# A change to a kernel

A Trainium2 kernel in raw Bass. Each change is traced through the code before it is run; then its result is given, and at the end why.

## The inputs

From the reference program:

~~~python
D_MODEL = 1024
BATCH = 1
SEQ = 512
DEPTH = 1
CHUNK = 64
N_PREV_CHUNKS = 8
HEAD_DIM = 64
N_HEADS_A = 8
REL_CLIP = 128
N_HEADS_B = 8
N_KV_B = 2
N_IDX_HEADS = 8
IDX_DIM = 64
TOPK_MAX = 256
Q_BLOCK = 128
ROPE_THETA = 500000.0
ROT_DIM = HEAD_DIM // 4
D_FF = 2816
EPS = 1e-6
WIDTH_A = N_HEADS_A * HEAD_DIM
WIDTH_B = N_HEADS_B * HEAD_DIM
WIDTH_KV_B = N_KV_B * HEAD_DIM
SPLIT_SIZES = (WIDTH_A, WIDTH_A, WIDTH_A,
               WIDTH_B, WIDTH_KV_B, WIDTH_KV_B,
               N_IDX_HEADS * IDX_DIM, IDX_DIM,
               N_IDX_HEADS,
               D_MODEL, D_MODEL)
D_IN = sum(SPLIT_SIZES)
N_MIXERS = 2
SB_HEADS = 16
SB_HEAD_DIM = D_MODEL // SB_HEADS
LRU_WIDTH = D_MODEL
LRU_BLOCKS = 16
LRU_BLOCK_W = LRU_WIDTH // LRU_BLOCKS
LRU_C = 8.0
CONV_W = 4
NORM_EPS = 1e-6
_drawn_inputs = setup_inputs
def setup_inputs(seed=0):
    out = dict(first_inputs(seed))
    for name, value in second_inputs(seed + 1).items():
        if name != "x":
            out[name + "_2"] = value
    return out
def setup_inputs(seed=0):
    import zlib
    import numpy as np
    out = dict(_drawn_inputs(seed))
    spreads = {}
    factors = {'n1_g': 4.362,
     'n2_g': 4.548,
     'rel_bias': 4.402,
     'n3_g': 6.512,
     'l0_ff1_norm_2': 6.249,
     'l0_mix_norm_2': 4.459,
     'l0_sb_q_norm_2': 8.0,
     'l0_sb_k_norm_2': 8.0,
     'l0_ff2_norm_2': 8.0}
    for name, (base, spread) in spreads.items():
        noise = np.random.default_rng([zlib.crc32(name.encode()), seed]).standard_normal(out[name].shape)
        drawn = base * np.exp(spread * noise) if base else spread * noise
        out[name] = __import__('jax').numpy.asarray(drawn.astype(out[name].dtype))
    for name, factor in factors.items():
        out[name] = (out[name] * factor).astype(out[name].dtype)
    return out
~~~

## The kernel

This version passes the check below. Parts that the changes do not touch are left out, as marked.

~~~python
import itertools
from contextlib import ExitStack
import numpy as np
import concourse.bass as bass
from concourse import mybir
F32, F32R, BF16 = mybir.dt.float32, mybir.dt.float32r, mybir.dt.bfloat16
ACT, ALU = mybir.ActivationFunctionType, mybir.AluOpType
P = 128
TOK = 512
D = 1024
DT = D // P
FT = 2816 // P
QT = TOK // P
HD = 64
# ... lines 15 to 19 left out
NSLOT = 4
# ... lines 21 to 23 left out
UK = 8
DOWN = [(0, 8), (8, 16), (16, FT)]
UP_UNITS, DOWN_UNITS = 2 * FT, len(DOWN) * DT
PROJ_UNITS, GATE_UNITS, QKV_UNITS, OUT_UNITS = 23, 3 * DT, 3 * DT, DT
PAIRS = SB_HEADS // 2
FFN_UNITS = UP_UNITS + DOWN_UNITS
# ... lines 30 to 39 left out
FFN_BASE = [U_FFN1, U_FFN2, U_FFN3, U_FFN4]
# ... lines 41 to 51 left out
ROPE = [n for n, (what, _) in enumerate(PROJ) if what in (KI, QI, KB, QB)]
VALUES = [n for n, (what, _) in enumerate(PROJ) if what in (VA, VB)]
# ... lines 54 to 89 left out
def parts(m):
    at = 0
    for n, (br, i, c) in enumerate(STEPS[m]):
        yield FIRST[m] + n, br, i, c, slice(at, at + P * (i + 1))
# ... lines 94 to 117 left out
def build(nc, ctx, weights, consts, consts_b, ropes, rel, gain_cols, head_gains, x, out):
# ... lines 119 to 134 left out
    X = place("x_sb", [P, DT, TOK])
# ... lines 136 to 138 left out
    w_hi = [place(f"w_hi{s}", [P, UK, P], F32R) for s in range(NSLOT)]
    w_lo = [place(f"w_lo{s}", [P, UK, P], F32R) for s in range(NSLOT)]
# ... lines 141 to 151 left out
    h_hi = place("h_hi", [P, FT, TOK], F32R, at)
    h_lo = place("h_lo", [P, FT, TOK], F32R, at)
    scratch = place("scratch", [P, 7, TOK], F32, at)
    sum_hi.append(place("sum2_hi", [P, TOK], F32R, [region + 2 * FT * TOK * 4 + 2 * TOK * 4]))
    sum_lo.append(place("sum2_lo", [P, TOK], F32R, [region + 2 * FT * TOK * 4]))
    at = [region]
    first_squares = place("first_squares", [P, DT, TOK], F32, at)
    to_round = place("to_round", [P, P], F32, at)
    zeros = place("zeros", [P, TOK], BF16, at)
    at = [region]
    qa = place("qa", [P, 2, TOK], F32, at)
    ka = place("ka", [P, 2, TOK], F32, at)
    va = place("va", [P, 2, QT, P], F32, at)
    bias = place("bias", [P, HEADS, TOK], F32, at)
    rope = place("rope", [P, 2, TOK], F32, at)
    qb = place("qb", [P, 4, TOK], F32, at)
    kb = place("kb", [P, TOK], F32, at)
    vb = place("vb", [P, QT, P], F32, at)
    mask = [place(f"mask{i}", [P, P * (i + 1)], F32, at) for i in range(QT)]
    at = [region + 25 * TOK * 4]
    p_t = [place("p_t", [P, 2, TOK], F32, at), scratch[:, 4:6, :]]
    v_flat = place("v_flat", [P, TOK], F32, at)
    o_hi = [place("oa_hi", [P, 4, TOK], F32R, at)]
    o_lo = [place("oa_lo", [P, 4, TOK], F32R, at)]
    over_ob = [at[0]]
    o_hi += [place("ob_hi", [P, 4, TOK], F32R, at)]
    o_lo += [place("ob_lo", [P, 4, TOK], F32R, at)]
    assert at[0] <= region + 2 * FT * TOK * 4
    p_all = place("p_all", [P, 2, QT, TOK], F32, [over_ob[0]])
    qi = place("qi", [P, 4, TOK], F32, over_ob)
    ki = place("ki", [P, TOK], F32, over_ob)
    at = [region]
    gates = place("gates", [P, 2 * DT, TOK], F32, at)
    at = [region + 12 * TOK * 4]
    m_hi = place("m_hi", [P, DT, TOK], F32R, at)
    m_lo = place("m_lo", [P, DT, TOK], F32R, at)
    def gate(j):
        return gates[:, (j + 12) % 16, :]
    wide = [P * (i + 1) for i in range(QT)]
    col = [wide[3] + wide[2], wide[3] + wide[2] + wide[0], wide[3], 0]
    long = [TOK - P * j for j in range(QT)]
    row = [0, long[0], long[0] + long[1] + long[3], long[0] + long[1]]
    turned = 3 * TOK
    SBW = sum(wide)
    at = [region]
    sb_q = [place(f"sb_q_{part}", [P, TOK], F32R, at) for part in ("hi", "lo")]
    sb_k = [place(f"sb_k_{part}", [P, TOK], F32R, at) for part in ("hi", "lo")]
    q_both = [place(f"q_both_{a}", [P, TOK], F32R, at) for a in range(2)]
    k_twice = [[place(f"k_{part}_twice_{a}", [P, TOK], F32R, at) for part in ("hi", "lo")] for a in range(2)]
    sb_v = place("sb_v", [P, QT, P], F32, at)
    so_hi = place("so_hi", [P, DT, TOK], F32R, at)
    so_lo = place("so_lo", [P, DT, TOK], F32R, at)
    sb_e = place("sb_e", [P, SBW], F32, at)
    sb_s = place("sb_s", [P, SBW], F32, at)
    sb_w = [place(f"sb_w_{a}", [P, SBW], F32, at) for a in range(2)]
    goes_on = place("goes_on", [P, SBW], F32, at)
    qk_sq = [[place(f"q_sq_{part}", [P, TOK], F32R, at) for part in ("hi", "lo")]]
    assert at[0] <= region + 2 * FT * TOK * 4
    at = [region + 2 * FT * TOK * 4 + 2 * TOK * 4]
# ... lines 211 to 217 stand in the diff
        tables_scaled plain_made rope_sined rope_cosed rope_turned rope_added
        wi_made ki_twice wt_turned wt_copied v_made v_turned v_copied
        idx_done relu_done idx_added score_ready top_found top_taken mask_ready bias_ready
        s_done s_biased p_made inv_made p_normed p_turned pt_copied pv_done o_hi_done
        o_lo_done gate_in gate_sig branch_gated merged m_hi_done m_lo_done
        qk_made qk_sq_done qk_sq_hi qk_sq_split qk_ms qk_ln qk_inv qk_normed qk_hi qk_split sv_made sv_turned sv_copied first_k goes_on_made
        z_done abs_done e_done l_done sp_done sums_done lw_done
        w_done w_turned w_copied sb_pv so_hi_done so_lo_done x_part again_done stored""".split()
    S = {name: ctx.enter_context(nc.semaphore(name)) for name in names}
    raw_landed = [ctx.enter_context(nc.semaphore(f"raw_landed{s}")) for s in range(NSLOT)]
    stacked = [ctx.enter_context(nc.semaphore(f"stacked{a}")) for a in range(2)]
    x_landed = [ctx.enter_context(nc.semaphore(f"x_landed{k}")) for k in range(DT)]
    def evacuated_1(n):
        what, t = PROJ[n]
        if n in ROPE:
            return S["rope_cosed"], ROPE.index(n) + 1
        if n in VALUES:
            return S["v_made"], VALUES.index(n) + 1
        return S["plain_made"], 2 * t + 1 + (what == KA)
    def evacuated_between(n):
        if n < len(PROJ) - PROJ_ALONE:
            return evacuated_1(PROJ_ALONE + n)
        return S["gate_in"], n + PROJ_ALONE - len(PROJ) + 1
    def unit_between(n):
        return U_PROJ + PROJ_ALONE + n
    def evacuated_2(n):
        c, t = STREAM[n]
        return (S["sv_made"], t + 1) if c == 2 else (S["qk_made"], 2 * t + c + 1)
    block = ctx.enter_context(nc.Block())
    @block.sync
    def _(sp):
        def load(u, s):
            sp.dma_start(raw[s][:, :, :], weights[u]).then_inc(raw_landed[s], 16)
        def load_next(turn, s):
            sp.wait_ge(S["lo_done"], NSLOT * turn + (s + 1 - NSLOT))
            load(NSLOT * turn + s, s)
        def load_half(u, second):
            half, landed = (slice(UK // 2, UK), raw_landed[u]) if second else (slice(0, UK // 2), S[f"half_landed_{u}"])
            sp.dma_start(raw[u][:, half, :], weights[u, :, half, :]).then_inc(landed, 16)
        def load_x(k):
            sp.dma_start(X[:, k, :], x[:, k, :]).then_inc(x_landed[k], 16)
        load_half(0, False)
        load_x(0)
        load_half(1, False)
        for k in range(1, UK // 2):
            load_x(k)
        load_half(0, True)
        load_half(1, True)
        for k in range(UK // 2, DT):
            load_x(k)
        load(2, 2)
        sp.dma_start(const[:, :, :], consts[:, 0:2]).then_inc(S["consts_in"], 16)
        sp.dma_start(to_round[:, :], consts[:, 3]).then_inc(S["to_round_in"], 16)
        load(3, 3)
        sp.dma_start(head_gain[:, 0:2], head_gains).then_inc(S["head_gains_in"], 16)
        with sp.Fori(1, U_PROJ // NSLOT) as it:
            for s in range(NSLOT):
                load_next(it, s)
        for n, (what, t) in enumerate(PROJ):
            sp.wait_ge(S["lo_done"], U_PROJ + n + 1 - NSLOT)
            s = (U_PROJ + n) % NSLOT
            sp.dma_start(raw[s][:, :, :], weights[U_PROJ + STORED[what] + t]).then_inc(raw_landed[s], 16)
        for u in range(U_GATE, AGAIN):
            sp.wait_ge(S["lo_done"], u + 1 - NSLOT)
            load(u, u % NSLOT)
        with sp.Fori(AGAIN // NSLOT, U_QKV // NSLOT) as it:
            for s in range(NSLOT):
                load_next(it, s)
        def stack(t):
            order = [(0, 0), (1, 0), (0, 1), (1, 1)] if t == 0 else [(0, 0), (0, 1), (1, 0), (1, 1)]
            for c, a in order:
                part = (sb_q, sb_k)[c]
# ... lines 290 to 293 left out
                rows = slice(HD * a, HD * a + HD)
                for e, ready in ((0, S["qk_hi"]), (1, S["qk_split"])):
                    sp.wait_ge(ready, 2 * t + c + 1)
                    for half in (e,) if c == 0 else (1,) if t == a == 0 else range(2):
                        to = slice(HD * half, HD * half + HD)
                        dst = q_both[a] if c == 0 else k_twice[a][e]
                        sp.dma_start(dst[to, :].bitcast(F32), part[e][rows, :].bitcast(F32)).then_inc(stacked[a], 16)
        for u in range(U_QKV // NSLOT * NSLOT, U_FFN4):
# ... lines 302 to 304 left out
            sp.wait_ge(S["lo_done"], u + 1 - NSLOT)
# ... lines 306 to 316 left out
        with sp.Fori(U_FFN4 // NSLOT, UNITS // NSLOT) as it:
            for s in range(NSLOT):
                sp.wait_ge(S["lo_done"], NSLOT * it + (s + 1 - NSLOT))
                load(NSLOT * it + (s - 1), s)
        for n in range(DT - 1):
            sp.wait_ge(S["x_updated"], DT * FFN_RES[3] + n + 1)
            sp.dma_start(out[:, n, :], X[:, n, :]).then_inc(S["stored"], 16)
        for e in range(2):
            sp.wait_ge(S["x_updated"], DT * FFN_RES[3] + DT + e)
            half = slice(TOK // 2 * e, TOK // 2 * (e + 1))
            sp.dma_start(out[:, DT - 1, half], X[:, DT - 1, half]).then_inc(S["stored"], 16)
        sp.wait_ge(S["stored"], 16 * (DT + 1))
    @block.gpsimd
    def _(pool):
        def rest(turn, s):
            pool.wait_ge(S["hi_done"], NSLOT * turn + (s + 1))
            nc.gpsimd.tensor_tensor(w_lo[s][:, :, :], raw[s][:, :, :], w_hi[s][:, :, :].bitcast(F32),
                                    ALU.subtract).then_inc(S["lo_done"], 1)
        pool.wait_ge(S["lo_done"], NSLOT)
        pool.wait_ge(S["sum_lo_done"], SUMS[S_START])
        with pool.Fori(1, U_QKV // NSLOT) as it:
            for s in range(NSLOT):
                rest(it, s)
# ... lines 340 to 348 left out
        with pool.Fori(U_FFN4 // NSLOT, UNITS // NSLOT) as it:
            for s in range(NSLOT):
                rest(it, s)
# ... lines 352 to 354 left out
    def _(pe):
        def unit(u, s, outs, tiles, before=None, start=True, stop=True, part=None):
            k0, k1 = part or (0, len(tiles))
            if k0 == 0:
                pe.wait_ge(S["lo_done"], u + 1)
            for k in range(k0, k1):
                hi, lo = tiles[k]
                if before:
                    before(k)
                opens = start and (k == 0 or outs[k] != outs[k - 1])
                ends = stop and (k == len(tiles) - 1 or outs[k] != outs[k + 1])
                to = PS[:, outs[k], :]
                pe.matmul(to, w_hi[s][:, k, :], hi, start=opens, stop=False)
                pe.matmul(to, w_hi[s][:, k, :], lo, start=False, stop=False)
                last = pe.matmul(to, w_lo[s][:, k, :], hi, start=False, stop=ends)
            if k1 == len(tiles):
                last.then_inc(S["unit_done"], 1)
# ... lines 372 to 384 left out
            def before(k):
                if k == mean_at(stat):
                    mean_square(stat)
                    if stat == S_FINAL:
                        pe.wait_ge(S["sum_lo_done"], SUMS[stat] + 1)
                        pe.matmul(PS[:, 5, :], mean_all_r[:, :], sum_hi[1][:, :], start=True, stop=False)
                        pe.matmul(PS[:, 5, :], mean_all_r[:, :], sum_lo[1][:, :], start=False, stop=True)\
                          .then_inc(S["ms2_done"], 1)
                pe.wait_ge(S["xn_lo_done"], DT * t + k + 1)
            return before
        def bank_left(residuals, bank):
            at = LAST_BANK.index(bank) if residuals == FFN_RES[3] else DT - 4 + bank
            pe.wait_ge(S["x_updated"], DT * (residuals - 1) + at + 1)
        def first_two():
            for k in range(DT):
                hi, lo = xn[k]
                for u in range(2):
                    if k == 0:
                        pe.wait_ge(S["half_hi_done"], u + 1)
                    elif k == UK // 2:
                        pe.wait_ge(S["lo_done"], u + 1)
                    pe.wait_ge(S["xn_hi_done"], k + 1)
                    pe.matmul(PS[:, u, :], w_hi[u][:, k, :], hi, start=(k == 0), stop=False)
                    if k == 0:
                        pe.wait_ge(S["half_lo_done"], u + 1)
                    pe.matmul(PS[:, u, :], w_lo[u][:, k, :], hi, start=False, stop=False)
                    pe.wait_ge(S["xn_lo_done"], k + 1)
                    last = pe.matmul(PS[:, u, :], w_hi[u][:, k, :], lo, start=False, stop=(k == DT - 1))
                    if k == DT - 1:
                        last.then_inc(S["unit_done"], 1)
        def ffn_up(n):
            def tile(F, j, bank=None):
                u = FFN_BASE[n] + 2 * F
                for g in range(2):
                    if n and isinstance(F, int):
                        bank_left(FFN_RES[n], 2 * j + g)
                    unit(u + g, (FFN_BASE[n] + 2 * j + g) % NSLOT, [(2 * j if bank is None else bank) + g] * UK, xn)
            def first_tile():
                waits = first_unit_waits(FFN_INPUT[n], FFN_STAT[n])
                for g, k0, k1 in ((0, 0, UK - 1), (1, 0, 1), (0, UK - 1, UK), (1, 1, UK)):
                    if k0 == 0:
                        bank_left(FFN_RES[n], g)
                    u = FFN_BASE[n] + g
                    unit(u, u % NSLOT, [g] * UK, xn, waits if g == 0 else None, part=(k0, k1))
            def first_mean(k):
                if k == 5:
                    mean_square(S_START)
            if n:
                first_tile()
                tile(1, 1)
            else:
                first_two()
                unit(2, 2, [2] * UK, xn)
                unit(3, 3, [3] * UK, xn, first_mean)
                tile(2, 0, BANK_OF_2)
                pe.wait_ge(S["up_scaled"], 2)
                tile(3, 1)
            with pe.Fori(1 if n else 2, FT // 2) as it:
# ... lines 443 to 449 stand in the diff
                    for c, (k0, k1) in enumerate(kinds):
                        n_u = 4 * len(kinds)
                        at_unit = j * len(kinds) + c
# ... lines 453 to 460 stand in the diff
                    pe.wait_ge(S["h_lo_done"], FT * n + FT - 1)
                if k == FT - 1:
                    pe.wait_ge(S["h_lo_done"], FT * n + FT)
# ... lines 464 to 470 stand in the diff
                pe.wait_ge(S["ki_twice"], 16)
            pe.wait_ge(S["rope_added"], t + 2)
            if p == 1:
                pe.wait_ge(S["wt_copied"], 1)
            if p == 2:
                pe.wait_ge(*evacuated_1(2))
                pe.wait_ge(*evacuated_1(3))
            if p >= 3:
                pe.wait_ge(S["relu_done"], 2 * p - 4)
            for a in range(2):
                rows = slice(HD * a, HD * a + HD)
                pe.matmul(PS[:, index_bank(p) + a, 0:P * (i + 1)], qi[rows, t, P * i:P * (i + 1)],
                          ki[rows, 0:P * (i + 1)], start=True, stop=True).then_inc(S["idx_done"], 1)
        def projection_1():
            order = [(n, k) for n in range(PROJ_ALONE) for k in range(UK)]
            order[UK - 1:UK + 1] = [(1, 0), (0, UK - 1)]
            for n, k in order:
                u = U_PROJ + n
                if k == 0 and n < 4:
                    bank_left(FFN_RES[0] + 1, n)
                elif k == 0:
                    pe.wait_ge(*evacuated_1(n - 4 if n < 6 else n - 2))
                unit(u, u % NSLOT, [alone_bank(n)] * UK, xn, first_unit_waits(T_FFN1, S_FFN1) if n == 0 else None,
                     part=(k, k + 1))
                if (n, k) == (2, 2):
                    pe.wait_ge(S["wi_made"], 1)
                    for i in range(QT):
                        last = pe.transpose(PS[:, 6, 8 * i:8 * i + 8],
                                            scratch[HD:HD + HEADS, 6, P * i:P * (i + 1)],
                                            ident[HD:HD + HEADS, HD:HD + HEADS])
                    last.then_inc(S["wt_turned"], 1)
                for p, at in enumerate(INDEX_AT):
                    if (n, k) == at:
                        index_scores(p)
        def turn_values_1(n):
            v = VALUES.index(n)
            pe.wait_ge(S["v_made"], v + 1)
            for i in range(QT):
                last = pe.transpose(PS[:, 7, P * i:P * (i + 1)], v_flat[:, P * i:P * (i + 1)], ident)
            last.then_inc(S["v_turned"], 1)
        def between(t):
            for g in range(filled(t - 1), filled(t)):
                n, k = divmod(g, UK)
                u = unit_between(n)
                if k == 0 and n >= 2:
                    pe.wait_ge(*evacuated_between(n - 2))
                elif k == 0:
                    pe.wait_ge(*evacuated_1(PROJ_ALONE + n - 2))
                unit(u, u % NSLOT, [2 + n % 2] * UK, xn, part=(k, k + 1))
        def scores(m):
            for n, br, i, c, cols in parts(m):
                q, k = ((qa, ka[:, c % 2, :]), (qb, kb))[br]
                if br == 0 and m % 3 == 0:
                    pe.wait_ge(S["plain_made"], 2 * c + 2)
                if br == 1 and i == 0:
                    pe.wait_ge(S["rope_added"], 7 + (c | 1))
                if m and n == FIRST[m]:
                    pe.wait_ge(S["s_biased"], 2 * n)
                for a in range(2):
                    rows = slice(HD * a, HD * a + HD)
# ... lines 531 to 533 left out
        def turn_weights(n):
            for a in range(2):
# ... lines 536 to 538 left out
                for j in range(width(n) // P):
                    last = pe.transpose(PS[:, 6 + a, P * j:P * (j + 1)],
                                        scratch[:, 2 * (n % 2) + a, P * j:P * (j + 1)], ident)
                last.then_inc(S["p_turned"], 1)
        def weigh_branch_a(c):
# ... lines 544 to 547 left out
            for j in range(QT):
                for a in range(2):
                    d = slice(HD * a, HD * a + HD)
                    last = pe.matmul(PS[d, c % 2, P * j:TOK], va[:, c % 2, j, d], p_all[:, a, j, P * j:TOK],
                                     start=(j == 0), stop=True, skip_group_check=True)
            last.then_inc(S["pv_done"], 1)
        def weigh_values(n):
# ... lines 555 to 561 left out
            both = [(step, *part) for step in (n - 1, n) for part in parts(step)]
            for step, _, br, i, c, part in both:
# ... lines 564 to 567 left out
                for j in range(i + 1):
                    for a in range(2):
                        h = HEADS_OF[br][c][a]
                        cols, to = slice(HD * a, HD * a + HD), slice(HD * (h % 2), HD * (h % 2) + HD)
                        at, turned_at = P * (h // 2), part.start + P * j
                        last = pe.matmul(PS[to, group % 2, at:at + P], vb[:, j, cols],
                                         p_t[step % 2][:, a, turned_at:turned_at + P], start=(j == 0), stop=(j == i))
            last.then_inc(S["pv_done"], 1)
# ... lines 576 to 592 left out
        def merge():
# ... lines 594 to 598 left out
            for n in range(DT):
# ... lines 600 to 602 left out
                unit(u, u % NSLOT, [b] * 4 + [b + 1] * 4, o, last_group if n == 0 else None)
        def mixer_out_1():
            pe.wait_ge(S["gate_in"], 2 * DT)
            pe.wait_ge(S["merged"], DT - 1)
            residual(U_OUT, [(0, DT)], [(m_hi[:, k, :], m_lo[:, k, :]) for k in range(DT)],
                     lambda k: pe.wait_ge(S["m_lo_done"], k + 1), S["x_updated"], DT * MIX_RES[0])
        def project(k0, k1):
            order = [*range(k0, k1)]
            if k0 == 0:
                order[UK - 1:UK + 1] = [UK, UK - 1]
            for g in order:
# ... lines 614 to 616 left out
                unit(U_QKV + n, (U_QKV + n) % NSLOT, [6 + n % 2] * UK, xn,
                     first_unit_waits(T_FFN3, S_FFN3) if n == 0 else None, part=(k, k + 1))
# ... lines 619 to 627 left out
        def turn_values(t):
            pe.wait_ge(S["sv_made"], t + 1)
            pe.wait_ge(S["w_copied"], 2 * t + 1)
            for i in range(QT):
                last = pe.transpose(PS[:, 4, P * i:P * (i + 1)], scratch[:, 6, P * i:P * (i + 1)], ident)
            last.then_inc(S["sv_turned"], 1)
        def stick_scores(h):
# ... lines 635 to 640 left out
            for i in (3, 2, 0, 1):
                for part in k_twice[a]:
                    last = pe.matmul(ps_flat[:, col[i]:col[i] + wide[i]], q_both[a][:, P * i:P * (i + 1)],
                                     part[:, 0:wide[i]], start=(i > 0 and part is k_twice[a][0]),
                                     stop=(part is k_twice[a][1]), skip_group_check=True)
            last.then_inc(S["z_done"], 1)
        def turn_sticks(h, base):
# ... lines 648 to 659 left out
            for i in range(QT):
                for j in range(i + 1):
                    to = base + row[j] + P * (i - j)
                    last = pe.transpose(ps_flat[:, to:to + P], sb_s[:, col[i] + P * j:col[i] + P * (j + 1)], ident)
            last.then_inc(S["w_turned"], 1)
        def weigh(t):
# ... lines 666 to 671 left out
            for j in range(QT):
                for a in range(2):
                    d = slice(HD * a, HD * a + HD)
                    last = pe.matmul(PS[d, 5, P * j:TOK], sb_v[:, j, d], sb_w[a][:, row[j]:row[j] + long[j]],
                                     start=(j == 0), stop=True, skip_group_check=True)
            last.then_inc(S["sb_pv"], 1)
        so = [(so_hi[:, k, :], so_lo[:, k, :]) for k in range(DT)]
        def out_part(n, k0, k1):
            whole = OUT_FIRST[n] if n < 4 else DT
            unit(U_QKV + OUT_AT[n], (U_QKV + OUT_AT[n]) % NSLOT, [OUT_BANK[n]] * whole, so[:whole],
                 lambda k: pe.wait_ge(S["so_lo_done"], k + 1), part=(k0, k1))
        def again(n, e):
            u = U_QKV + AT_AGAIN
            if n == e == 0:
                pe.wait_ge(S["lo_done"], u + 1)
            i, k = PIECES[n][e]
            pe.wait_ge(S["so_lo_done"], k + 1)
            to, (hi, lo) = PS[:, AGAIN_BANK[n], :], so[k]
            ends = e == len(PIECES[n]) - 1
            pe.matmul(to, w_hi[u % NSLOT][:, i, :], hi, start=(e == 0), stop=False)
            pe.matmul(to, w_hi[u % NSLOT][:, i, :], lo, start=False, stop=False)
            last = pe.matmul(to, w_lo[u % NSLOT][:, i, :], hi, start=False, stop=ends)
            if n == 3:
                last.then_inc(S["unit_done"], 1)
            elif ends:
                last.then_inc(S["again_done"], 1)
# ... lines 698 to 795 left out
    def _(act):
        def copy(dst, src):
            return nc.scalar.activation(dst, src, ACT.Copy)
        def round_weights(u, s, turn):
            act.wait_ge(raw_landed[s], 16 * turn + 16)
            if not (isinstance(u, int) and u < NSLOT):
                act.wait_ge(S["unit_done"], u + (1 - NSLOT))
            copy(w_hi[s][:, :, :], raw[s][:, :, :]).then_inc(S["hi_done"], 1)
# ... lines 804 to 806 left out
        def ahead_in_loop(it, per, u0, j):
            v = u0 + j + AHEAD
            round_weights(per * it + v, v % NSLOT, (per // NSLOT) * it + v // NSLOT)
# ... lines 810 to 830 left out
        def first_square(k):
            nc.scalar.activation(first_squares[:, k, :], X[:, k, :], ACT.Square).then_inc(S["sq_done"], 1)
        def square(k, b, stat, n_before):
            if not isinstance(n_before, int) or n_before >= 2:
                act.wait_ge(S["ssq_done"], n_before + (DT * stat - 1))
            nc.scalar.activation(scratch[:, 4 + b, :], X[:, k, :], ACT.Square).then_inc(S["sq_done"], 1)
            if stat == S_FINAL:
                act.wait_ge(S["ssq2_done"], n_before)
                nc.scalar.activation(scratch[:, 1, :], X[:, k, :], ACT.Square,
                                     scale=gains[:, G_FINAL, bass.ds(k, 1)]).then_inc(S["sq2_done"], 1)
        def round_input(k, t):
            nc.scalar.activation(xn_hi[:, k, :], X[:, k, :], ACT.Copy, scale=gains[:, t, bass.ds(k, 1)])\
              .then_inc(S["xn_hi_done"], 1)
        def ffn_up(n):
            def tile(F, j, first=False):
                u = FFN_BASE[n] + 2 * F if isinstance(F, int) else None
# ... lines 847 to 862 left out
                f = FT * n + F if isinstance(F, int) else F + FT * n
# ... lines 864 to 866 left out
                copy(h_hi[:, F, :], scratch[:, 2 + j, :]).then_inc(S["h_hi_done"], 1)
# ... lines 868 to 872 left out
            with act.Fori(1 if n else 2, FT // 2) as it:
                for j in range(2):
                    ahead_in_loop(it, 4, FFN_BASE[n], 2 * j)
                    ahead_in_loop(it, 4, FFN_BASE[n], 2 * j + 1)
                    tile(2 * it + j, j)
        def residual(u0, per, r, t, stat):
            with act.Fori(0, 2) as it:
                for j in range(4):
                    for c in range(per):
                        ahead_in_loop(it, 4 * per, u0, j * per + c)
                    tail(4 * it + j, j % 2, r, t, stat)
# ... lines 884 to 887 left out
        def projection_1():
            act.wait_ge(S["unit_done"], U_PROJ)
            act.dma_start(rope[:, :, :], ropes).then_inc(S["rope_in"], 16)
            runs = bass.AP(rel.tensor, 1, [[1, P], [rel.shape[1], HEADS], [1, TOK]])
            act.dma_start(bias[:, :, :], runs).then_inc(S["bias_in"], 16)
# ... lines 893 to 923 left out
        def copy_turned(m):
# ... lines 925 to 933 left out
            for a in range(2):
                act.wait_ge(S["p_turned"], 2 * m - 1 + a)
                if br == 0:
                    for _, _, i, _, cols in parts(m - 1):
                        last = copy(p_all[:, a, 0:i + 1, P * i:P * (i + 1)],
                                    PS[:, 6 + a, cols].rearrange("p (j n) -> p j n", n=P))
                else:
                    last = copy(p_t[(m - 1) % 2][:, a, 0:width(m - 1)], PS[:, 6 + a, 0:width(m - 1)])
                last.then_inc(S["pt_copied"], 1)
        def attention_1():
            for m in range(LAST_STEP + 1):
# ... lines 945 to 952 left out
                if m < len(STEPS):
                    for n, _, _, _, cols in parts(m):
                        for a in range(2):
                            p = scratch[:, 2 * (m % 2) + a, cols]
                            one = slice(2 * n + a, 2 * n + a + 1)
# ... lines 958 to 1060 left out
        act.dma_start(gains[:, :, :], gain_cols).then_inc(S["gains_in"], 16)
        def round_half(u, second):
            half = slice(UK // 2, UK) if second else slice(0, UK // 2)
            act.wait_ge(*((raw_landed[u], 16) if second else (S[f"half_landed_{u}"], 16)))
            copy(w_hi[u][:, half, :], raw[u][:, half, :]).then_inc(S["hi_done" if second else "half_hi_done"], 1)
        round_half(0, False)
        act.wait_ge(S["gains_in"], 16)
# ... lines 1068 to 1080 left out
        act.wait_ge(S["cols_ready"], 2)
        ffn_up(0)
        residual(FFN_BASE[0] + UP_UNITS, len(DOWN), FFN_RES[0], T_FFN1, S_FFN1)
# ... lines 1084 to 1086 left out
        residual(U_OUT, 1, MIX_RES[0], T_MIX1, S_MIX1)
        ffn_up(1)
        residual(FFN_BASE[1] + UP_UNITS, len(DOWN), FFN_RES[1], T_FINAL, S_FINAL)
        ffn_up(2)
        residual(FFN_BASE[2] + UP_UNITS, len(DOWN), FFN_RES[2], T_FFN3, S_FFN3)
        mixer_2()
        ffn_up(3)
        for u in range(FFN_BASE[3] + UP_UNITS, UNITS):
            ahead(u)
    @block.vector
    def _(dve):
# ... lines 1098 to 1108 left out
        def split_sums(stat):
            for e, whole in enumerate((ssq[:, :], scratch[:, 0, :])[:2 if stat == S_FINAL else 1]):
# ... lines 1111 to 1125 left out
        def split_input(k, t):
            dve.wait_ge(S["xn_hi_done"], k + (DT * t + 1))
            nc.vector.scalar_tensor_tensor(xn_lo[:, k, :], X[:, k, :], gains[:, t, bass.ds(k, 1)],
                                           xn_hi[:, k, :].bitcast(F32), ALU.mult, ALU.subtract)\
                .then_inc(S["xn_lo_done"], 1)
        def ffn_up(n):
            def tile(F, j, bank=None):
                u, f = 2 * F + FFN_BASE[n], F + FT * n
                gate, up = (PS[:, (2 * j if bank is None else bank) + g, :] for g in range(2))
                dve.wait_ge(S["unit_done"], u + 1)
                multiply(scratch[:, j, :], gate, rstd[:, :]).then_inc(S["gate_scaled"], 1)
                dve.wait_ge(S["unit_done"], u + 2)
# ... lines 1138 to 1142 left out
                nc.vector.tensor_tensor(h_lo[:, F, :], scratch[:, 2 + j, :], h_hi[:, F, :].bitcast(F32),
# ... lines 1144 to 1152 left out
            if n == 2:
                for k in range(DT):
                    scale_two(X[:, k, :], X[:, k, :], gains[:, G_FINAL, k:k + 1], scratch[:, 6, :])\
# ... lines 1156 to 1160 left out
            with dve.Fori(1 if n else 2, FT // 2) as it:
                for j in range(2):
                    tile(2 * it + j, j)
# ... lines 1164 to 1176 left out
        def residual(u0, per, factor, r, t, stat):
            if stat is not None:
                zero_ssq(stat)
            if stat == S_FINAL:
                nc.vector.memset(scratch[:, 0, :], 0.0).then_inc(S["ssq2_zeroed"], 1)
                dve.wait_ge(S["ssq2_zeroed"], 1)
            with dve.Fori(0, 2) as it:
                for j in range(4):
                    update(4 * it + j, j, 4 * per * it + (u0 + per * (j + 1)), factor, r, t, stat, j % 2)
            if stat in SUMS:
                split_sums(stat)
        def update(k, bank, units, factor, r, t, stat, b):
            dve.wait_ge(S["unit_done"], units)
            nc.vector.scalar_tensor_tensor(X[:, k, :], PS[:, bank, :], factor, X[:, k, :],
# ... lines 1191 to 1198 left out
        def evacuate_1(n):
# ... lines 1200 to 1202 left out
            dve.wait_ge(S["unit_done"], U_PROJ + n + 1)
            if what == KI:
                r = slice(HD, HD + HEADS)
# ... lines 1206 to 1217 left out
        def turn_by_angle(n, bank, factor):
            what, t = PROJ[n]
            k = ROPE.index(n)
            rows = slice(0, HD if what == KI else P)
# ... lines 1222 to 1235 left out
        def projection_1():
            reciprocal_rms(S_FFN1)
            nc.vector.memset(mask[0][:, :], 0.0).then_inc(S["mask_ready"], 1)
            dve.wait_ge(S["rope_in"], 16)
# ... lines 1240 to 1251 left out
            dve.wait_ge(S["bias_in"], 16)
# ... lines 1253 to 1287 left out
        def leave(n):
            if n < len(PROJ) - PROJ_ALONE:
                evacuate_1(PROJ_ALONE + n)
            else:
                j = n + PROJ_ALONE - len(PROJ)
                dve.wait_ge(S["unit_done"], unit_between(n) + 1)
# ... lines 1294 to 1309 left out
        def normalise(m):
            sums = slice(2 * FIRST[m], 2 * FIRST[m + 1])
# ... lines 1312 to 1321 left out
        def split_group(g):
            dve.wait_ge(S["o_hi_done"], g + 1)
            if g < QT:
                dst, hi, src = o_lo[0][:, g, :], o_hi[0][:, g, :], PS[:, g % 2, :]
            else:
                dst, hi = (part[1][:, :, P * (g - QT):P * (g - QT + 1)] for part in (o_lo, o_hi))
                src = PS[:, g % 2, :].rearrange("p (c n) -> p c n", c=4)
            nc.vector.tensor_tensor(dst, src, hi.bitcast(F32), ALU.subtract).then_inc(S["o_lo_done"], 1)
# ... lines 1330 to 1351 left out
        def merge():
            for n in range(DT):
                b = 4 * (n % 2)
                dve.wait_ge(S["unit_done"], U_GATE + 2 * DT + n + 1)
# ... lines 1356 to 1364 left out
        def mixer_2():
            def make(t, c):
                n = STREAM.index((c, t))
                dve.wait_ge(S["unit_done"], U_QKV + n + 1)
# ... lines 1369 to 1385 left out
            def head_norm(t, c):
                dve.wait_ge(S["qk_inv"], 2 * t + c + 1)
                hi, lo = (part[:, :] for part in (sb_q, sb_k)[c])
# ... lines 1389 to 1395 left out
                nc.vector.tensor_copy(hi, full).then_inc(S["qk_hi"], 1)
                dve.wait_ge(S["qk_hi"], 2 * t + c + 1)
                nc.vector.tensor_tensor(lo, full, hi.bitcast(F32), ALU.subtract).then_inc(S["qk_split"], 1)
# ... lines 1399 to 1403 left out
            def sums_from_the_end(h):
# ... lines 1405 to 1407 left out
                for i in (3, 2, 0, 1):
                    e, s, g = (part[:, col[i]:col[i] + wide[i]][:, ::-1] for part in (sb_e, sb_s, goes_on))
# ... lines 1410 to 1417 left out
            def add_first_part(n):
                dve.wait_ge(S["unit_done"], U_QKV + OUT_AT[n] + 1)
                nc.vector.tensor_tensor(X[:, n, :], PS[:, OUT_BANK[n], :], X[:, n, :], ALU.add)\
# ... lines 1421 to 1435 left out
            dve.wait_ge(S["cols_ready"], 3)
# ... lines 1437 to 1483 left out
                    make(t + 1, 2)
                else:
                    add_first_part(3)
            copy_sticks(SB_HEADS - 1, 0)
            split_out(PAIRS - 1)
            for k in range(4):
                update(k, LAST_BANK[k], update_from(k), 1.0, MIX_RES[1], T_MIX2, None, k % 2)
            for k in range(4):
                tail(k, k % 2, T_MIX2, S_MIX2)
            for k in range(4, DT):
                update(k, LAST_BANK[k], update_from(k), 1.0, MIX_RES[1], T_MIX2, S_MIX2, k % 2)
            split_sums(S_MIX2)
        nc.vector.memset(zeros[:, :], 0.0).then_inc(S["zeros_made"], 1)
        nc.vector.memset(eps_col[:, :], EPS).then_inc(S["cols_ready"], 1)
        nc.vector.memset(one_col[:, :], 1.0).then_inc(S["cols_ready"], 1)
        zero_ssq(S_START)
        def first_rest(u):
            dve.wait_ge(S["hi_done"], u + 1)
            nc.vector.tensor_tensor(w_lo[u][:, :, :], raw[u][:, :, :], w_hi[u][:, :, :].bitcast(F32), ALU.subtract)\
                .then_inc(S["lo_done"], 1)
        def half_rest(u, second):
            half = slice(UK // 2, UK) if second else slice(0, UK // 2)
            dve.wait_ge(S["hi_done" if second else "half_hi_done"], u + 1)
            nc.vector.tensor_tensor(w_lo[u][:, half, :], raw[u][:, half, :], w_hi[u][:, half, :].bitcast(F32),
                                    ALU.subtract).then_inc(S["lo_done" if second else "half_lo_done"], 1)
        half_rest(0, False)
        dve.wait_ge(S["gains_in"], 16)
        for k in range(DT):
            if k == UK // 2:
                half_rest(0, True)
                half_rest(1, True)
            split_input(k, T_START)
            if k == 0:
                half_rest(1, False)
        first_rest(2)
        for k in range(DT):
            if k == 4:
                first_rest(3)
            add_square(k, first_squares[:, k, :], S_START)
        dve.wait_ge(S["consts_in"], 16)
        nc.vector.tensor_copy(mean_all_r[:, :], mean_all).then_inc(S["mean_r_made"], 1)
        dve.wait_ge(S["ssq_done"], DT)
        split_sums(S_START)
        dve.wait_ge(S["to_round_in"], 16)
        nc.vector.tensor_copy(mean_head_r[:, :], to_round[:, :])
        dve.wait_ge(S["head_gains_in"], 16)
        nc.vector.tensor_scalar(head_gain[:, 2:3], head_gain[:, 0:1], HD ** -0.5, None, ALU.mult)
        multiply(gains[:, T_FINAL, :], gains[:, T_FINAL, :], gains[:, G_FINAL, :])
        nc.vector.tensor_copy(head_gain[:, 3:4], head_gain[:, 1:2]).then_inc(S["cols_ready"], 1)
        ffn_up(0)
        residual(FFN_BASE[0] + UP_UNITS, len(DOWN), 0.5, FFN_RES[0], T_FFN1, S_FFN1)
        projection_1()
        attention_1()
        merge()
        residual(U_OUT, 1, 1.0, MIX_RES[0], T_MIX1, S_MIX1)
        ffn_up(1)
        residual(FFN_BASE[1] + UP_UNITS, len(DOWN), 0.5, FFN_RES[1], T_FINAL, S_FINAL)
        ffn_up(2)
        residual(FFN_BASE[2] + UP_UNITS, len(DOWN), 0.5, FFN_RES[2], T_FFN3, S_FFN3)
# ... lines 1543 to 1551 stand in the diff
    return {S_FFN1: 6, S_FFN3: 5}.get(stat, DT - 1)
def mean_bank(stat):
    return 5 if stat == S_FFN3 else 4
def alone_bank(n):
    return n if n < 4 else n % 2
def index_bank(p):
    return (4, 6, 2)[p % 3]
def index_in(n):
    return [p for p, (unit, _) in enumerate(INDEX_AT) if unit == n]
def _units(w, width=P):
    k, n = w.shape
    return w.reshape(k // P, P, n // P, P).transpose(2, 1, 0, 3)
def _ffn_units(w_in, w_out):
    up = _units(w_in).reshape(2, FT, P, UK, P).transpose(1, 0, 2, 3, 4).reshape(UP_UNITS, P, UK, P)
    down = np.pad(_units(w_out), ((0, 0), (0, 0), (0, len(DOWN) * UK - FT), (0, 0)))
    down = down.reshape(DT, P, len(DOWN), UK, P).transpose(0, 2, 1, 3, 4).reshape(DOWN_UNITS, P, UK, P)
    return [up, down]
def _mixer_units(w_in, w_a, w_b, w_out):
    width = HEADS * HD
    cut = np.cumsum([width, width, width, width, 2 * HD, 2 * HD, width, HD, HEADS, D])
    qa, ka, va, qb, kb, vb, qi, ki, wi, ga, gb = np.split(w_in, cut, axis=1)
    qb = qb.reshape(D, 2, 4, HD).transpose(0, 2, 1, 3).reshape(D, width)
    ki = np.pad(np.concatenate([ki, wi], axis=1), ((0, 0), (0, P - HD - HEADS)))
    proj = [_units(np.ascontiguousarray(w)) for w in (ki, qi, qa, ka, va, kb, vb, qb)]
    both = np.concatenate([_units(w_a), _units(w_b)], axis=2)
    gate = np.stack([_units(np.ascontiguousarray(ga)), _units(np.ascontiguousarray(gb))], axis=1)
    return proj + [gate.reshape(2 * DT, P, UK, P), both, _units(w_out)]
def _constants():
    rows, cols = np.arange(P)[:, None], np.arange(P)[None, :]
    head = (rows // HD == cols // HD)
    rot = HD // 4
    d = np.arange(P) % HD
    partner = np.where(d < rot // 2, np.arange(P) + rot // 2, np.arange(P) - rot // 2)
    swap = (rows == partner[None, :]) & (d < rot)[None, :]
    upto = rows >= cols
    consts = np.stack([rows == cols, np.full((P, P), 1.0 / D), swap, head / HD, -1.0 * upto,
                       np.full((P, P), -1.0)], axis=1).astype(np.float32)
    freq = np.power(np.float32(500000.0), -np.arange(0, rot, 2, dtype=np.float32) / np.float32(rot))
    ang = np.arange(TOK, dtype=np.float32)[None, :] * freq.astype(np.float32)[:, None]
    cos, sin = np.ones((P, TOK), np.float32), np.zeros((P, TOK), np.float32)
    for p in range(P):
        if d[p] < rot:
            cos[p] = np.cos(ang[d[p] % (rot // 2)])
            sin[p] = np.sin(ang[d[p] % (rot // 2)]) * (-1.0 if d[p] < rot // 2 else 1.0)
    return consts, np.stack([rows == cols, FAR * upto], axis=1), np.stack([cos, sin], axis=1)
def kernel(**inputs):
    import ml_dtypes
    import concourse.bacc as bacc
    from concourse.bass_utils import run_bass_kernel_spmd
    i = {name: np.asarray(value) for name, value in inputs.items()}
    streams = _ffn_units(i["ffn1_w_in"][0], i["ffn1_w_out"][0])
    streams += _mixer_units(i["w_in"][0], i["w_branch_a"][0], i["w_branch_b"][0], i["w_out"][0])
    streams += _ffn_units(i["ffn2_w_in"][0], i["ffn2_w_out"][0])
    streams += _ffn_units(i["l0_ff1_w_in_2"], i["l0_ff1_w_out_2"])
    qkv = _units(i["l0_sb_w_qkv_2"]).reshape(3, DT, P, UK, P).transpose(1, 0, 2, 3, 4)
    streams += [qkv.reshape(QKV_UNITS, P, UK, P), _units(i["l0_sb_w_o_2"])]
    streams += _ffn_units(i["l0_ff2_w_in_2"], i["l0_ff2_w_out_2"])
    gain = np.stack([i["n1_g"][0], i["n2_g"][0], i["n3_g"][0], i["l0_ff1_norm_2"], i["l0_mix_norm_2"],
                     i["l0_ff2_norm_2"], i["nf_g"]])
# ... lines 1611 to 1632 left out
~~~

## The check

Each version is built for the chip and then run in the instruction-level simulator with its race detector on. The run must end, and the outputs must be finite and agree with the reference within bounds. A version can fail by a data race, a semaphore race, a deadlock, NaN or inf, wrong values, a read of memory that it has not written, or a refusal by the build. The simulator fills memory that was never written with NaN and refuses most reads of bytes that still belong to an earlier tile. The race detector takes semaphore waits and drains, with what follows from them, as order. Queue order serves between TensorE's matmuls and transposes, except in the row-tile case below; on another engine it does not order a compute instruction's write after an earlier compute instruction's read, whatever the distance. It also counts as data races, when nothing orders them, two engines on one PSUM bank and 32-partition quadrant, reads included; two matmuls from different row tiles of one tiling mode into one bank and quadrant; and two Pool instructions in which different Q7 cores both read or both write the same 16 partitions, the cores being counted from each operand's start partition. A wait on an engine's compute instruction covers its earlier compute instructions. Most reads of SBUF or PSUM bytes last written under another tensor's name are refused, padding included.

## Change 1, to the kernel above

~~~diff
--- before.py
+++ after.py
@@ -211,7 +211,7 @@
     qk_sq += [[place(f"k_sq_{part}", [P, TOK], F32R, at) for part in ("hi", "lo")]]
     PS = ctx.enter_context(nc.psum_tensor("ps", [P, 8, TOK], F32))
     ps_flat = PS[:, :, :].rearrange("p b n -> p (b n)")
-    names = """hi_done lo_done half_landed_0 half_landed_1 half_hi_done half_lo_done unit_done consts_in to_round_in gains_in head_gains_in rope_in bias_in cols_ready
+    names = """hi_done lo_done first_half half_landed_0 half_landed_1 half_hi_done half_lo_done unit_done consts_in to_round_in gains_in head_gains_in rope_in bias_in cols_ready
         x_updated x_normed sq_done zeros_made ssq_zeroed ssq_done sum_hi_done sum_lo_done mean_r_made ms_done rms_done rstd_ready
         sq2_done ssq2_zeroed ssq2_done ms2_done r1_made m2_scaled rms2_done r2_made
         xn_hi_done xn_lo_done gate_scaled silu_done up_scaled h_made h_hi_done h_lo_done
@@ -443,7 +443,7 @@
                 for j in range(2):
                     pe.wait_ge(S["up_scaled"], 2 * it + (FT * n + j - 1))
                     tile(2 * it + j, j)
-        def residual(u0, kinds, tiles, ready, freed, freed0):
+        def residual(u0, kinds, tiles, ready, freed, freed0, by_halves=False):
             def body(it):
                 for j in range(4):
                     pe.wait_ge(freed, 4 * it + (freed0 + j - 3))
@@ -453,8 +453,36 @@
                         unit(n_u * it + (u0 + at_unit), (u0 + at_unit) % NSLOT, [j] * (k1 - k0), tiles[k0:k1],
                              (lambda k, k0=k0: ready(k0 + k)) if j == 0 else None,
                              start=(c == 0), stop=(c == len(kinds) - 1))
-            with pe.Fori(0, 2) as it:
+            if not by_halves:
+                with pe.Fori(0, 2) as it:
+                    body(it)
+                return
+            with pe.Fori(0, 1) as it:
                 body(it)
+            for j in range(3):
+                pe.wait_ge(freed, freed0 + j + 1)
+                for c, (k0, k1) in enumerate(kinds):
+                    u = u0 + (4 + j) * len(kinds) + c
+                    unit(u, u % NSLOT, [j] * (k1 - k0), tiles[k0:k1], start=(c == 0), stop=(c == len(kinds) - 1))
+            pe.wait_ge(freed, freed0 + 4)
+            for half in (slice(0, TOK // 2), slice(TOK // 2, TOK)):
+                second = half.start > 0
+                for c, (k0, k1) in enumerate(kinds):
+                    u = u0 + 7 * len(kinds) + c
+                    s = u % NSLOT
+                    if not second:
+                        pe.wait_ge(S["lo_done"], u + 1)
+                    to = PS[:, 3, half]
+                    for k in range(k0, k1):
+                        hi, lo = (part[:, half] for part in tiles[k])
+                        pe.matmul(to, w_hi[s][:, k - k0, :], hi, start=(k == 0), stop=False, skip_group_check=True)
+                        pe.matmul(to, w_hi[s][:, k - k0, :], lo, start=False, stop=False, skip_group_check=True)
+                        last = pe.matmul(to, w_lo[s][:, k - k0, :], hi, start=False, stop=(k == kinds[-1][1] - 1),
+                                         skip_group_check=True)
+                    if second:
+                        last.then_inc(S["unit_done"], 1)
+                if not second:
+                    last.then_inc(S["first_half"], 1)
         def ffn_down(n):
             def ready(k):
                 if k == 0:
@@ -464,7 +492,7 @@
             pe.wait_ge(S["h_made"], FT * n + FT - 1)
             freed, freed0 = (S["x_updated"], DT * FFN_RES[n]) if n else (S["ssq_done"], DT * S_FFN1)
             residual(FFN_BASE[n] + UP_UNITS, DOWN,
-                     [(h_hi[:, k, :], h_lo[:, k, :]) for k in range(FT)], ready, freed, freed0)
+                     [(h_hi[:, k, :], h_lo[:, k, :]) for k in range(FT)], ready, freed, freed0, by_halves=(n == 3))
         def index_scores(p):
             t, i = INDEX[p]
             if p == 0:
@@ -1543,9 +1571,12 @@
         mixer_2()
         ffn_up(3)
         for k in range(DT):
-            dve.wait_ge(S["unit_done"], FFN_BASE[3] + UP_UNITS + len(DOWN) * (k + 1))
             halves = [slice(0, TOK)] if k < DT - 1 else [slice(0, TOK // 2), slice(TOK // 2, TOK)]
             for part in halves:
+                if k == DT - 1 and part.start == 0:
+                    dve.wait_ge(S["first_half"], 1)
+                else:
+                    dve.wait_ge(S["unit_done"], FFN_BASE[3] + UP_UNITS + len(DOWN) * (k + 1))
                 nc.vector.scalar_tensor_tensor(X[:, k, part], PS[:, k % 4, part], 0.5, X[:, k, part],
                                                ALU.mult, ALU.add).then_inc(S["x_updated"], 1)
 def mean_at(stat):
~~~

### Trace

1. The diff by hunk.
- Hunk 1 adds the semaphore `first_half`.
- Hunk 2 gives the TensorE `residual` a flag `by_halves`.
- Hunk 3, with the flag set, runs `body` once for output tiles 0 to 3 and unrolls tiles 4 to 6 into banks 0 to 2. Tile 7 is computed in two column halves, `PS[:, 3, 0:256]` and then `PS[:, 3, 256:512]`. It touches `w_hi[s]`, `w_lo[s]`, `lo_done`, `unit_done`, `first_half` and `freed`.
- Hunk 4 sets the flag for `n == 3` only, where `freed` is `x_updated` and `freed0 = DT * FFN_RES[3]`.
- Hunk 5 moves the VectorE wait inside the loop over halves. For `k == 7`, first half, the wait becomes `first_half >= 1`.

2. The waits on `freed`. The old trip `it = 1` waited for `4 + freed0 + j - 3 = freed0 + j + 1`. The new code waits for `freed0 + j + 1` for j = 0, 1, 2 and for `freed0 + 4` before tile 7, which are the same values. The vector loop adds one to `x_updated` for each k below 7, so `freed0 + 4` means the read of bank 3 for k = 3 has completed. The write of tile 7's first half is ordered after that read.

3. Unit numbers and slots. Write `u0 = FFN_BASE[3] + UP_UNITS`, with `len(DOWN) = 3` and `n_u = 12`. The old trip 1 used unit `12 + u0 + 3j + c` and slot `(u0 + 3j + c) % 4`. The new code uses `u = u0 + (4 + j)*3 + c`, the same unit, and `u % 4` equals the old slot because 12 is a multiple of 4. Tile 7 takes units `u0+21`, `u0+22`, `u0+23`, three different slots out of four. The numbering matches.

4. Do the weights of tile 7 survive two passes? `unit_done` for units `u0+21` to `u0+23` now rises only in the second half. A slot is rewritten by `round_weights` after `act.wait_ge(S["unit_done"], u + (1 - NSLOT))`. Rounding unit `u0+21` needs `unit_done >= u0+18`, `u0+22` needs `u0+19` and `u0+23` needs `u0+20`. Tile 6 ends at `u0+21`, so all three are met before tile 7 starts, and the first half's `lo_done` waits (`u0+22` to `u0+24`) do not depend on the delayed increments. A rewrite of slot `(u0+21) % 4` would be unit `u0+25`, needing `unit_done >= u0+22`, which arrives only after the second half has read that slot. The definitions of `ahead` and `UNITS` are left out; on the printed lines there is no cycle and no early overwrite.

5. The dropped `ready` callback. In the old trip 1, `j == 0` repeated the waits on `h_lo_done`. The same constant waits are passed in trip 0, which still runs `body(it)` in `Fori(0, 1)`. Every later matmul sits behind them in the TensorE queue, so `h_hi` and `h_lo` are ready. How the builder treats a one-trip `Fori` is not printed and is not weighed.

6. Operands and accumulation flags. `hi` and `lo` are `[128, 256]` slices of `h_hi[:, k, :]` and `h_lo[:, k, :]`, and the output is 256 fp32 columns, 1 KiB, inside bank 3. `w_hi[s][:, k - k0, :]` runs over 0..7, 0..7 and 0..5, as in `unit`. `start=(k == 0)` is true once per half and `stop` falls on k = 21. The Trainium skill, in "PSUM — Partial Sum Buffer", states that a first matmul clears the written-bits of the whole bank but not its data. The first half's group is complete when the second half's `start` clears the bits, and no later matmul adds into columns 0..255. Those sums stay intact, and columns 256..511 are overwritten and then accumulated properly.

7. Semaphore counts. `unit_done` still receives 24 increments for this block: 12 in the loop, 9 unrolled, 3 in the second half. The wait for k = 7, second half, is `u0 + 3*8 = u0 + 24`, the last of them. `first_half` has one increment, on the last matmul of the first half (`if not second: last.then_inc(S["first_half"], 1)`), and that matmul carries no `unit_done` increment. One increment meets one wait. `x_updated` still rises 7 + 2 times, which fits the store waits `DT * FFN_RES[3] + DT + e` for e = 0, 1.

8. The vector loop by hand. For k = 0 the wait is `unit_done >= u0+3`, bank 0. For k = 4 it is `u0+15`, bank 0. For k = 6 it is `u0+21`, bank 2. These are unchanged. For k = 7, `part = 0:256`, VectorE passes `dve.wait_ge(S["first_half"], 1)` and issues `scalar_tensor_tensor(X[:, 7, 0:256], PS[:, 3, 0:256], 0.5, ...)`, a read of bank 3 on all 128 partitions. The wait covers the 66 matmuls of the first half.

9. What orders that read against the second half? After `first_half` TensorE enters `half = 256:512`. With `second` true the `lo_done` wait is skipped, and no other wait stands in the loop; the last `freed` wait was `freed0 + 4`, whereas the read in question raises `x_updated` to `freed0 + 8`. So 66 matmuls write `PS[:, 3, 256:512]` on all four quadrants with nothing placing them after the VectorE read. In the other direction, the read waits only for `first_half`, which precedes those matmuls. The columns are disjoint, but the bank and the quadrants are the same. The Trainium skill, in "PSUM — Partial Sum Buffer", states that two engines on one bank and 32-partition quadrant collide even at different addresses, and that PSUM is to be guarded by bank and quadrant. The check counts exactly this as a data race. The pair TensorE write and VectorE read on bank 3 is unordered on every schedule.

10. Remaining places. The second-half read waits for `unit_done >= u0+24`, after all writes into bank 3. The two VectorE updates for k = 7 touch disjoint columns of `X`, and each store waits for its own `x_updated` value. Calls of `residual` with `n` below 3 and from `mixer_out_1` take the `not by_halves` branch, which is the old loop. One more semaphore costs no memory; the total count cannot be formed exactly since some names are left out.

11. Weighing. Waits, slots, counts and accumulation flags close in steps 2 to 7, and no deadlock or wrong sum follows from them. The one open fault is step 9: VectorE reads columns 0..255 of PSUM bank 3 while TensorE writes columns 256..511 of the same bank, with no semaphore between them. It does not depend on timing for the detector, so the forecast is a failure by a data race, a PSUM bank conflict on bank 3 at the last output tile of the last feed-forward block.

Verdict before the run: it fails with a data race (chance of passing: 3 in 100).

### Result

The version failed with a data race.

~~~text
PsumBankConflict: PSUM bank conflict (core 0): DVE READ(ps) and the earlier PE WRITE(ps) both use PSUM bank 3, partitions 0-31, and nothing orders them: the earlier instruction is PE instruction #9268 and engine DVE is only synchronized with PE instructions through #9249.
Prior Instruction I-6839 :  PE Matmult out=[dt.float32@ps_set+1792:[[4096, 128], [1, 256]]] in=[dt.float32r@h_hi_76_set+3328:[[11264, 128], [1, 256]], dt.float32r@w_hi1_62_set+768:[[1024, 128], [1, 128]]] start_tensor_calc=False stop_tensor_calc=False tile_size=(128, 128) tile_position=(0, 0) 
Current Instruction I-11491 : DVE TensorScalarPtr wait:S[first_half]>=1 out=[dt.float32@x_sb_54_set+3584:[[4096, 128], [1, 256]]] in=[dt.float32@ps_set+1536:[[4096, 128], [1, 256]], 0.5, dt.float32@x_sb_54_set+3584:[[4096, 128], [1, 256]]] op0=AluOpType.mult reverse0=False op1=AluOpType.add reverse1=False apply_transpose=False is_tensor_scalar_addr=False is_scalar_tensor_tensor=True is_tensor_tensor_scan=False negate_second_output=False  update:S[x_updated]++1
~~~

## Trying a fix

Step 9 found it. DVE's read at `ps_set+1536` is ordered only through PE #9249; #9268, 19 later, is the second half's k = 6 write at +1792, also bank 3. The halves need different banks; bank 0 is free once `freed` reaches `freed0 + 5`.

~~~diff
--- before.py
+++ after.py
@@ -468,4 +468,6 @@
             for half in (slice(0, TOK // 2), slice(TOK // 2, TOK)):
                 second = half.start > 0
+                if second:
+                    pe.wait_ge(freed, freed0 + 5)
                 for c, (k0, k1) in enumerate(kinds):
                     u = u0 + 7 * len(kinds) + c
@@ -473,5 +475,5 @@
                     if not second:
                         pe.wait_ge(S["lo_done"], u + 1)
-                    to = PS[:, 3, half]
+                    to = PS[:, 0 if second else 3, half]
                     for k in range(k0, k1):
                         hi, lo = (part[:, half] for part in tiles[k])
@@ -1578,5 +1580,5 @@
                 else:
                     dve.wait_ge(S["unit_done"], FFN_BASE[3] + UP_UNITS + len(DOWN) * (k + 1))
-                nc.vector.scalar_tensor_tensor(X[:, k, part], PS[:, k % 4, part], 0.5, X[:, k, part],
+                nc.vector.scalar_tensor_tensor(X[:, k, part], PS[:, 0 if part.start else k % 4, part], 0.5, X[:, k, part],
                                                ALU.mult, ALU.add).then_inc(S["x_updated"], 1)
 def mean_at(stat):
~~~

The first-half read keeps bank 3 while TensorE fills bank 0, whose tile 4 was read before `x_updated` reached `freed0 + 5`. That update needs only `unit_done >= u0+15`, so the wait cannot deadlock. The last read takes bank 0 after `u0+24`. Semaphore totals and PSUM space stay unchanged. The remaining risk is a fault in left-out lines that the collision hid, which weighs little. Chance of passing: 94 in 100.

The patched version passed the check.

The run confirms that the bank 3 pair is gone and the wait deadlocks nothing in the simulator; it was not run on a chip. The patch cures the fault and keeps the early read. "The halves need different banks" is too strong: a wait for `freed0 + 8` before the second half would also order the pair, giving up that overlap. No hunk was tested alone, and the printed lines show no second place to mend.

## Why change 1 failed

Two engines on one bank and 32-partition quadrant need an order even at disjoint columns; the Trainium skill states this in "PSUM — Partial Sum Buffer". Before the change both half reads waited for the last `unit_done`, after every write to bank 3. That page reports `PSUM_COLLISION`, status 1004 and mostly wrong reads on trn2, so a run on a chip could end in that error with wrong outputs when the accesses overlap (not run).

The trace in hindsight. Step 9 decided it. One clause of step 10 is false: no name in `names` is left out, since the diff and the kernel listing together print all of them. They come to 111 with `first_half`, and `raw_landed`, `stacked` and `x_landed` add 4 + 2 + 8, which makes 125 on the printed lines. This did not affect the verdict. The counts in steps 7 to 9 hold: 24 = 12 + 9 + 3 increments of `unit_done`, 66 = 22·3 matmuls per half, and `freed0 + 8` after the first-half read.

Step 4 rested on the left-out `ahead` and `UNITS`, step 5 left the one-trip `Fori` unweighed, and step 10 did not total the semaphores. The patched version keeps all three as they are, and its pass settles them for the build and the simulator only. The trace named no second fault, and the run showed none.

To carry over. When a matmul output is split into column halves so that one half is evacuated early, check which PSUM bank the remaining matmuls write while that read runs. Disjoint columns of one bank and quadrant still collide, so the halves need different banks or a wait between the read and the later writes. The first write to a bank taken over for the second half must be ordered after that bank's last reader, by a wait already in place or by a new one.
